# RMSNorm statistics: the cross-partition sum of squares moved from one fp32 matmul to a split pair of F32R matmuls

A Trainium2 kernel in raw Bass, reviewed for correctness before it was run.

## The reference

~~~python
import jax, jax.numpy as jnp
from jax import lax
import numpy as np
D_MODEL = 1024
BATCH = 1
SEQ = 512
DEPTH = 2
N_MIXERS = 2
MEM_LEN = 256
EPS = 1e-6
HG_HEADS = 8
HG_DIM = D_MODEL // HG_HEADS
HG_WIDTH = HG_HEADS * HG_DIM
HG_CHUNK = 64
GM_CHUNK = 128
GM_GROUPS = 8
GM_WIDTH = 2 * D_MODEL
GM_GROUP_DIM = GM_WIDTH // GM_GROUPS
XA_HEADS = 4
XA_DIM = D_MODEL // XA_HEADS
XA_WIDTH = XA_HEADS * XA_DIM
D_FF = 2816
N_HGRN = (DEPTH + 1) // 2
N_GMLP = DEPTH // 2
HG_IN = 4 * HG_WIDTH + XA_WIDTH
GM_IN = 2 * GM_WIDTH + XA_WIDTH
kernel_name = "hybrid_hgrn2_gmlp_memory_macaron"
def rmsnorm(x, g):
    xf = x.astype(jnp.float32)
    y = xf * lax.rsqrt(jnp.mean(xf * xf, axis=-1, keepdims=True) + EPS)
    return (y * g.astype(jnp.float32)).astype(x.dtype)
def layernorm(x, g, b):
    xf = x.astype(jnp.float32)
    mu = jnp.mean(xf, axis=-1, keepdims=True)
    xc = xf - mu
    y = xc * lax.rsqrt(jnp.mean(xc * xc, axis=-1, keepdims=True) + EPS)
    return (y * g.astype(jnp.float32) + b.astype(jnp.float32)).astype(x.dtype)
def swiglu_ffn(h, w_in, w_out):
    gate, up = jnp.split(h @ w_in, 2, axis=-1)
    return (jax.nn.silu(gate) * up) @ w_out
def memory_attention(zq, mem_k, mem_v):
    B, T, _ = zq.shape
    q = zq.reshape(B, T, XA_HEADS, XA_DIM)
    s = jnp.einsum('bthd,bmhd->bhtm', q, mem_k).astype(jnp.float32) * (XA_DIM ** -0.5)
    p = jax.nn.softmax(s, axis=-1).astype(mem_v.dtype)
    o = jnp.einsum('bhtm,bmhd->bthd', p, mem_v)
    return o.reshape(B, T, XA_WIDTH)
def hgrn2_recurrence(q, k, v, log_f):
    B, T, H, Dk = q.shape
    Dv = v.shape[-1]
    n = T // HG_CHUNK
    def to_chunks(a):
        return a.reshape(B, n, HG_CHUNK, H, a.shape[-1]).transpose(1, 0, 3, 2, 4)
    qc, kc, vc, lc = to_chunks(q), to_chunks(k), to_chunks(v), to_chunks(log_f)
    causal = jnp.tril(jnp.ones((HG_CHUNK, HG_CHUNK), dtype=bool))
    def step(S, inp):
        qn, kn, vn, ln = inp
        b = jnp.cumsum(ln, axis=2)
        b_last = b[:, :, -1:, :]
        q_dec = qn * jnp.exp(b)
        k_inv = kn * jnp.exp(-b)
        a = jnp.einsum('bhtk,bhsk->bhts', q_dec, k_inv)
        a = jnp.where(causal, a, 0.0)
        o = jnp.einsum('bhts,bhsv->bhtv', a, vn) + jnp.einsum('bhtk,bhkv->bhtv', q_dec, S)
        S_new = jnp.exp(b_last[:, :, 0, :])[..., None] * S + jnp.einsum(
            'bhsk,bhsv->bhkv', kn * jnp.exp(b_last - b), vn)
        return S_new, o
    S0 = jnp.zeros((B, H, Dk, Dv), jnp.float32)
    _, o = lax.scan(step, S0, (qc, kc, vc, lc))
    return o.transpose(1, 0, 3, 2, 4).reshape(B, T, H, Dv)
def hgrn2_mixer(zq, zf, zi, zg, lb, gnorm_g):
    B, T, _ = zq.shape
    shp = (B, T, HG_HEADS, HG_DIM)
    q = jax.nn.silu(zq.astype(jnp.float32)).reshape(shp)
    lbh = lb.astype(jnp.float32).reshape(HG_HEADS, HG_DIM)
    f = lbh + (1.0 - lbh) * jax.nn.sigmoid(zf.astype(jnp.float32).reshape(shp))
    k = 1.0 - f
    v = zi.astype(jnp.float32).reshape(shp)
    o = hgrn2_recurrence(q, k, v, jnp.log(f))
    o = rmsnorm(o, gnorm_g) * jax.nn.silu(zg.astype(jnp.float32).reshape(shp))
    return o.reshape(B, T, HG_WIDTH).astype(zq.dtype)
def chunked_spatial_gating(zu, zv, ln_g, ln_b, w_s, b_s):
    B, T, _ = zu.shape
    n = T // GM_CHUNK
    u = jax.nn.gelu(zu, approximate=False)
    v = layernorm(jax.nn.gelu(zv, approximate=False), ln_g, ln_b)
    vc = v.reshape(B, n, GM_CHUNK, GM_GROUPS, GM_GROUP_DIM)
    causal = jnp.tril(jnp.ones((GM_CHUNK, GM_CHUNK), dtype=bool))
    w = jnp.where(causal[None], w_s, 0.0).astype(v.dtype)
    mixed = jnp.einsum('gts,bnsgc->bntgc', w, vc) + b_s.T.astype(v.dtype)[None, None, :, :, None]
    return u * mixed.reshape(B, T, GM_WIDTH)
def setup_inputs(seed: int = 0) -> dict:
    key = jax.random.key(seed)
    ks = iter(jax.random.split(key, 32))
    def nrm(shape, scale):
        return jax.random.normal(next(ks), shape, jnp.float32) * scale
    def gain(shape):
        return 1.0 + nrm(shape, 0.05)
    return {
        "x": nrm((BATCH, SEQ, D_MODEL), 1.0),
        "mem": nrm((BATCH, MEM_LEN, D_MODEL), 1.0),
        "mem_norm": gain((D_MODEL,)),
        "lb_logits": nrm((DEPTH + 1, HG_WIDTH), 0.1),
        "ffn1_norm": gain((DEPTH, D_MODEL)),
        "ffn1_w_in": nrm((DEPTH, D_MODEL, 2 * D_FF), D_MODEL ** -0.5),
        "ffn1_w_out": nrm((DEPTH, D_FF, D_MODEL), D_FF ** -0.5),
        "mix_norm": gain((DEPTH, D_MODEL)),
        "mem_w_kv": nrm((DEPTH, D_MODEL, 2 * XA_WIDTH), D_MODEL ** -0.5),
        "hgrn_w_in": nrm((N_HGRN, D_MODEL, HG_IN), D_MODEL ** -0.5),
        "hgrn_gnorm": gain((N_HGRN, HG_DIM)),
        "hgrn_w_out": nrm((N_HGRN, HG_WIDTH + XA_WIDTH, D_MODEL), (HG_WIDTH + XA_WIDTH) ** -0.5),
        "gmlp_w_in": nrm((N_GMLP, D_MODEL, GM_IN), D_MODEL ** -0.5),
        "gmlp_ln_g": gain((N_GMLP, GM_WIDTH)),
        "gmlp_ln_b": nrm((N_GMLP, GM_WIDTH), 0.02),
        "gmlp_w_s": nrm((N_GMLP, GM_GROUPS, GM_CHUNK, GM_CHUNK), GM_CHUNK ** -0.5),
        "gmlp_b_s": 1.0 + nrm((N_GMLP, GM_GROUPS, GM_CHUNK), 0.1),
        "gmlp_w_out": nrm((N_GMLP, GM_WIDTH + XA_WIDTH, D_MODEL), (GM_WIDTH + XA_WIDTH) ** -0.5),
        "ffn2_norm": gain((DEPTH, D_MODEL)),
        "ffn2_w_in": nrm((DEPTH, D_MODEL, 2 * D_FF), D_MODEL ** -0.5),
        "ffn2_w_out": nrm((DEPTH, D_FF, D_MODEL), D_FF ** -0.5),
        "final_norm": gain((D_MODEL,)),
    }
def reference(x, mem, mem_norm, lb_logits, ffn1_norm, ffn1_w_in, ffn1_w_out, mix_norm, mem_w_kv,
              hgrn_w_in, hgrn_gnorm, hgrn_w_out, gmlp_w_in, gmlp_ln_g, gmlp_ln_b, gmlp_w_s, gmlp_b_s,
              gmlp_w_out, ffn2_norm, ffn2_w_in, ffn2_w_out, final_norm):
    B, T, _ = x.shape
    M = mem.shape[1]
    mem_n = rmsnorm(mem, mem_norm)
    lower_bounds = jnp.cumsum(jax.nn.softmax(lb_logits.astype(jnp.float32), axis=0), axis=0)
    for i in range(DEPTH):
        x = x + 0.5 * swiglu_ffn(rmsnorm(x, ffn1_norm[i]), ffn1_w_in[i], ffn1_w_out[i])
        h = rmsnorm(x, mix_norm[i])
        mk, mv = jnp.split(mem_n @ mem_w_kv[i], 2, axis=-1)
        mk = mk.reshape(B, M, XA_HEADS, XA_DIM)
        mv = mv.reshape(B, M, XA_HEADS, XA_DIM)
        j = i // N_MIXERS
        if i % N_MIXERS == 0:
            z = h @ hgrn_w_in[j]
            zq, zf, zi, zg, zx = jnp.split(z, [HG_WIDTH, 2 * HG_WIDTH, 3 * HG_WIDTH, 4 * HG_WIDTH], axis=-1)
            o_mix = hgrn2_mixer(zq, zf, zi, zg, lower_bounds[i], hgrn_gnorm[j])
            w_out = hgrn_w_out[j]
        else:
            z = h @ gmlp_w_in[j]
            zu, zv, zx = jnp.split(z, [GM_WIDTH, 2 * GM_WIDTH], axis=-1)
            o_mix = chunked_spatial_gating(zu, zv, gmlp_ln_g[j], gmlp_ln_b[j], gmlp_w_s[j], gmlp_b_s[j])
            w_out = gmlp_w_out[j]
        o_mem = memory_attention(zx, mk, mv)
        x = x + jnp.concatenate([o_mix, o_mem], axis=-1) @ w_out
        x = x + 0.5 * swiglu_ffn(rmsnorm(x, ffn2_norm[i]), ffn2_w_in[i], ffn2_w_out[i])
    return rmsnorm(x, final_norm)
_drawn_inputs = setup_inputs
def setup_inputs(seed=0):
    import zlib
    import numpy as np
    out = dict(_drawn_inputs(seed))
    spreads = {}
    factors = {'mem_norm': 8.0,
     'lb_logits': 49.357,
     'gmlp_ln_g': 18.53,
     'gmlp_ln_b': 46.871,
     'hgrn_gnorm': 5.54,
     'gmlp_b_s': 6.622,
     'ffn2_norm': 6.035}
    for name, (base, spread) in spreads.items():
        noise = np.random.default_rng([zlib.crc32(name.encode()), seed]).standard_normal(out[name].shape)
        drawn = base * np.exp(spread * noise) if base else spread * noise
        out[name] = __import__('jax').numpy.asarray(drawn.astype(out[name].dtype))
    for name, factor in factors.items():
        out[name] = (out[name] * factor).astype(out[name].dtype)
    return out
~~~

## The kernel before

This version passed the check below.

Parts that the change does not touch are left out, as marked.

~~~python
from contextlib import ExitStack
import numpy as np
import concourse.bass as bass
from concourse import mybir
from concourse.alu_op_type import AluOpType as ALU
F32 = mybir.dt.float32
F32R = mybir.dt.float32r
I32 = mybir.dt.int32
ACT = mybir.ActivationFunctionType
AX_X = mybir.AxisListType.X
P = 128
EPS = 1e-6
D = 1024
DB = D // P
T = 512
MEM = 256
MB = MEM // P
FF = 2816
FB = FF // P
HEADS = 8
CHUNK = 64
NCH = T // CHUNK
TB = T // P
GW = 2048
GB = GW // P
GROUPS = 8
XH = 4
XSCALE = 256 ** -0.5
KU = 8
KV_SHIFT = 16
LANES = 4
VECTORS = (("mem_norm", DB), ("ffn1_norm", 2 * DB), ("mix_norm", 2 * DB), ("ffn2_norm", 2 * DB),
           ("lb_logits", 3 * DB), ("hgrn_gnorm", 1), ("gmlp_ln_g", GB), ("gmlp_ln_b", GB))
ROWS = {}
# ... lines 35 to 38 left out
NROWS = _at
# ... lines 40 to 51 left out
def hybrid_trunk(nc, a, out):
# ... lines 53 to 59 left out
    LAST = len(phases) - 1
    HALF = LANES * P
    FINAL_LANES = 2 * (FB // 2)
# ... lines 63 to 69 left out
    OUT_ROWS = {"ffn_out": [(0, 0, 8), (8, 8, 8), (16, 16, FB - 16)],
                "hgrn_out": [(8, 16, 8), (0, 0, 8)],
                "gmlp_out": [(16, 16, 8), (0, 0, 8), (8, 8, 8)]}
    GAINS = [ROWS["ffn1_norm"], ROWS["mix_norm"], ROWS["ffn2_norm"],
             ROWS["ffn1_norm"] + DB, ROWS["mix_norm"] + DB, ROWS["ffn2_norm"] + DB]
    k_scratch = nc.dram_tensor("k_scratch", (16, P, MEM), F32).ap()
    v_scratch = nc.dram_tensor("v_scratch", (16, P, MEM), F32).ap()
    KV_QUADS = ("k", "k", "v", "v", "k", "k", "v", "v")
    def kv_turn_of(it):
        return KV_QUADS[:it].count(KV_QUADS[it])
    with ExitStack() as ctx:
        def sb(name, shape, dt=F32):
            return ctx.enter_context(nc.sbuf_tensor(name, shape, dt))
        sems = {}
        def sem(name):
            if name not in sems:
                sems[name] = ctx.enter_context(nc.semaphore(name))
            return sems[name]
        ident = sb("ident", [P, P])
        ones = sb("ones", [P, P])
        q_row = sb("q_row", [P, P])
        small = sb("small", [P, 96])
        x = sb("x", [P, DB, T])
        with nc.sbuf_tensor("raw", [P, LANES * KU * P + P], F32) as raw:
            pass
        w_lo = sb("w_lo", [P, LANES * KU * P + P], F32R)
        w_hi = sb("w_hi", [P, LANES * KU * P + P], F32R)
        def lane_of(buffer, q, j):
            at = KU * P * j + (KV_SHIFT if type(q) is int and q < kv.end_quad else 0)
            return buffer[:, at:at + KU * P].rearrange("p (k c) -> p k c", c=P)
        rstd = sb("rstd", [P, T])
        with nc.sbuf_tensor("sq_parts", [P, 2, T], F32R) as sq_parts:
            pass
        sq = sb("sq", [P, 2, T])
        tmp = sb("tmp", [P, 6, T])
        pair = sb("pair", [P, 2, T])
        bs_all = sb("bs_all", [P, GROUPS, P])
        with nc.sbuf_tensor("h_hi", [P, DB, T], F32R) as h_hi, nc.sbuf_tensor("h_lo", [P, DB, T], F32R) as h_lo:
            pass
        out_rows = sb("out_rows", [P, 2 * DB, T])[:, 0:DB, :].rearrange("p b t -> p (b t)").rearrange(
            "p (tb c) -> p tb c", tb=TB)
        with nc.sbuf_tensor("act_hi", [P, 24, T], F32R) as act_hi, nc.sbuf_tensor("act_lo", [P, 24, T], F32R) as act_lo:
            pass
        work = sb("work", [P, 48, T])
        ones_r = sb("ones_r", [P, P], F32R)
        vecs = sb("vecs", [P, NROWS])
        acc = [ctx.enter_context(nc.psum_tensor(f"acc{i}", [P, T], F32)) for i in range(LANES)]
        mix = [ctx.enter_context(nc.psum_tensor(f"mix{i}", [P, T], F32)) for i in range(4)]
        sq_sum, sq_one = sq[:, 0, :], sq[:, 1, :]
        mem_hi = act_hi[:, 0:4, :].rearrange("p b (k m) -> p (b k) m", k=2)
        mem_lo = act_lo[:, 0:4, :].rearrange("p b (k m) -> p (b k) m", k=2)
        mem_raw = work[:, 40:44, :].rearrange("p b t -> p (b t)").rearrange("p (mb c) -> p mb c", mb=MB)
        mem_junk = work[:, 36:38, :].rearrange("p b t -> p (b t)")
        x_raw = work[:, 16:24, :].rearrange("p b t -> p (b t)").rearrange("p (tb c) -> p tb c", tb=TB)
        vec_rows = work[:, 38, 0:P]
        def halves_at(b, n):
            return act_hi[:, b:b + n, :] if b < 24 else act_lo[:, b - 24:b - 24 + n, :]
        def f32(ap):
            return ap.bitcast(F32)
        def loop(eng, lo, hi, body):
            if hi - lo == 1:
                body(lo)
            else:
                with eng.Fori(lo, hi) as it:
                    body(it)
        def stand_alone(eng):
            eng.sem_inc(sem("wait_passed"), 1)
        def ahead(q, j):
            return (q, j + 2) if j + 2 < LANES else (q + 1, j - 2)
        def blocks_ahead(kind, r, g):
            rows = OUT_ROWS[kind]
            return rows[(r + (g >= 2)) % len(rows)][2]
        w_loaded = [sem(f"w_loaded{j}") for j in range(LANES)]
        w_hi_ready, w_lo_ready = sem("w_hi_ready"), sem("w_lo_ready")
        unit_done = sem("unit_done")
        acc_read = sem("acc_read")
        h_hi_ready, h_lo_ready = sem("h_hi_ready"), sem("h_lo_ready")
        sq_ready, sq_sum_ready = sem("sq_ready"), sem("sq_sum_ready")
        ss_done, var_ready, std_ready, rstd_ready = (sem("ss_done"), sem("var_ready"), sem("std_ready"),
                                                     sem("rstd_ready"))
        silu_done, prod_done, act_hi_ready, act_lo_ready = (sem("silu_done"), sem("prod_done"), sem("act_hi_ready"),
                                                            sem("act_lo_ready"))
        class Final:
            def __init__(self, phase):
                self.ph = phase
                self.gain = bs_all[:].rearrange("p g t -> p (g t)")
# ... lines 156 to 231 left out
            def first_scaled(self, act, tb):
                act.wait_ge(sem("final_rstd"), tb + 1)
                act.activation(self.rows(tb, 0), self.rows(tb, 0), ACT.Copy,
                               scale=self.rstd[:, tb:tb + 1]).then_inc(sem("rows_by_scalar"), 1)
            def vector(self, dve, lo):
# ... lines 237 to 250 left out
            def scalar(self, act, hi):
                act.preload_act_table(ACT.Sqrt)
                for lane in range(FINAL_LANES):
                    if 1 <= lane <= DB:
                        act.wait_ge(sem("x_back"), lane)
                        act.activation(out_rows[:, :, (lane - 1) * P:lane * P],
                                       mix[(lane - 1) % 2][:].rearrange("p (tb c) -> p tb c", tb=TB),
                                       ACT.Copy).then_inc(sem("x_by_token"), 1)
                    behind = lane - FB // 2
                    if behind in (1, 2):
# ... lines 261 to 284 left out
        class Attention:
# ... lines 286 to 308 left out
            def split_top(self, act, s):
                for what, h in self.split_of(s):
                    n = XH * self.layer + h
                    if what == "k":
                        act.wait_ge(sem("k_loaded"), 16 * (self.layer + 1))
                        if h >= 2:
                            act.wait_ge(sem("scores_done"), n - 1)
                        act.activation(self.k_hi[:, h % 2, :], self.k_raw[:, h, :], ACT.Copy).then_inc(sem("k_hi"), 1)
                    else:
                        act.wait_ge(sem("v_loaded"), 16 * (self.layer + 1))
                        if h >= 2:
                            act.wait_ge(sem("pv_done"), n - 1)
                        act.activation(self.v_hi[:, h % 2, :], self.v_raw[:, h, :], ACT.Copy).then_inc(sem("v_hi"), 1)
            def split_rest(self, dve, s):
                for what, h in self.split_of(s):
                    n = XH * self.layer + h
                    if what == "k":
                        dve.wait_ge(sem("k_hi"), n + 1)
                        dve.tensor_tensor(self.k_lo[:, h, :], self.k_raw[:, h, :], f32(self.k_hi[:, h % 2, :]),
                                          ALU.subtract).then_inc(sem("k_lo"), 1)
                    else:
                        dve.wait_ge(sem("v_hi"), n + 1)
                        dve.tensor_tensor(self.v_lo[:, h, :], self.v_raw[:, h, :], f32(self.v_hi[:, h % 2, :]),
                                          ALU.subtract).then_inc(sem("v_lo"), 1)
            def tensor(self, pe, s):
                if s % 2 == 0 and 0 <= (s - 4) // 2 < XH and s >= 4:
# ... lines 335 to 376 left out
            def vector(self, dve, s):
                if 1 <= s <= 2 * XH:
# ... lines 379 to 383 left out
                    dve.tensor_tensor(self.q_lo[:, u % 4, :], tmp[:, 4 + u % 2, :], f32(self.q_hi[:, u % 4, :]),
                                      ALU.subtract).then_inc(sem("q_lo"), 1)
                if s % 2 == 0 and s >= 4 and (s - 4) // 2 < XH:
                    n = XH * self.layer + (s - 4) // 2
                    for mb in range(MB):
                        dve.wait_ge(sem("pT_hi"), 2 * n + mb + 1)
                        dve.tensor_tensor(self.pT_lo[:, mb, :], mix[2 + mb][:], f32(self.pT_hi[:, mb, :]),
                                          ALU.subtract).then_inc(sem("pT_lo"), 1)
                if s % 2 == 1 and s >= 3 and (s - 3) // 2 < XH:
                    n = XH * self.layer + (s - 3) // 2
# ... lines 394 to 400 left out
                if s % 2 == 1 and s >= 5 and (s - 5) // 2 < XH:
                    h = (s - 5) // 2
                    n = XH * self.layer + h
                    for dv in range(2):
                        b = 16 + 2 * h + dv
                        dve.wait_ge(sem("o_mem_hi"), 2 * n + dv + 1)
                        dve.tensor_tensor(act_lo[:, b, :], mix[2 + dv][:], f32(act_hi[:, b, :]),
                                          ALU.subtract).then_inc(sem("o_mem_lo"), 1)
                if s % 2 == 1 and s >= 3 and (s - 3) // 2 < XH:
                    n = XH * self.layer + (s - 3) // 2
# ... lines 411 to 416 left out
            def scalar(self, act, s):
                if 1 <= s <= 2 * XH:
                    u = s - 1
                    act.wait_ge(acc_read, self.ph.g0 + u + 1)
                    if u >= 4:
                        act.wait_ge(sem("scores_done"), XH * self.layer + u // 2 - 1)
                    act.activation(self.q_hi[:, u % 4, :], tmp[:, 4 + u % 2, :], ACT.Copy).then_inc(sem("q_hi"), 1)
                if s % 2 == 1 and s >= 5 and (s - 5) // 2 < XH:
                    h = (s - 5) // 2
                    n = XH * self.layer + h
                    act.wait_ge(sem("pv_done"), n + 1)
                    for dv in range(2):
                        act.activation(act_hi[:, 16 + 2 * h + dv, :], mix[2 + dv][:],
                                       ACT.Copy).then_inc(sem("o_mem_hi"), 1)
                if s % 2 == 1 and s >= 3 and (s - 3) // 2 < XH:
                    h = (s - 3) // 2
# ... lines 433 to 440 left out
                if s % 2 == 0 and s >= 4 and (s - 4) // 2 < XH:
# ... lines 442 to 446 left out
                    for mb in range(MB):
                        act.activation(self.pT_hi[:, mb, :], mix[2 + mb][:], ACT.Copy).then_inc(sem("pT_hi"), 1)
        class Hgrn:
            def __init__(self, phase):
# ... lines 451 to 461 left out
            def tensor(self, pe, h, j, finish):
# ... lines 463 to 505 left out
                if j == 3:
                    pe.wait_ge(sem("o_sq_lo"), n + 1)
                    pe.matmul(mix[2][:], ones_r[:], self.sq_hi, start=True, stop=False)
                    pe.matmul(mix[2][:], ones_r[:], self.sq_lo, start=False, stop=True).then_inc(sem("oss_done"), 1)
            def unit_of(self, h, j):
                return LANES * (self.ph.q0 + 2 + h) + j
            def vector(self, dve, h, j, own, mixer, finish):
                n = h - 1
                if j == 0:
# ... lines 515 to 533 left out
                    if finish:
                        dve.wait_ge(sem("o_hi"), n)
                        dve.tensor_tensor(act_lo[:, h - 2, :], tmp[:, 4, :], f32(act_hi[:, h - 2, :]),
                                          ALU.subtract).then_inc(sem("o_lo"), 1)
                if j == 2:
                    if own:
# ... lines 540 to 561 left out
                if j == 3 and mixer:
                    dve.wait_ge(sem("o_sq_hi"), n + 1)
                    dve.tensor_tensor(self.sq_lo, tmp[:, 4, :], f32(self.sq_hi), ALU.subtract).then_inc(sem("o_sq_lo"), 1)
                if j == 3 and own:
                    dve.wait_ge(unit_done, self.unit_of(h, 3))
# ... lines 567 to 572 left out
                    dve.tensor_tensor(tmp[:, 2, :].rearrange("p (c t) -> p c t", t=CHUNK),
                                      b3[:, :, CHUNK - 1:CHUNK].to_broadcast([P, NCH, CHUNK]), b3,
                                      ALU.subtract).then_inc(sem("rest_ready"), 1)
                    dve.wait_ge(sem("eb_ready"), h + 1)
                    dve.tensor_copy(self.decay.rearrange("p (c o) -> p c o", o=1),
# ... lines 578 to 581 left out
            def scalar(self, act, h, j, own, mixer, finish):
                n = h - 1
                g_at = self.ph.g0 + 2 * XH + LANES * h
                if j == 0:
# ... lines 586 to 591 left out
                    if mixer:
                        act.wait_ge(acc_read, g_at)
                        act.activation(tmp[:, 3, :], tmp[:, 2, :], ACT.Exp, scale=-1.0).then_inc(sem("g_exp"), 1)
                        act.wait_ge(sem("g_exp"), n + 1)
                        act.activation(tmp[:, 3, :], tmp[:, 3, :], ACT.Identity, bias=ones[:, 0:1]).then_inc(sem("g_den"), 1)
                    if own:
                        act.wait_ge(acc_read, g_at + 1)
                        act.activation(tmp[:, 1, :], tmp[:, 0, :], ACT.Exp, scale=-1.0).then_inc(sem("q_exp"), 1)
                        act.wait_ge(sem("q_exp"), h + 1)
                        act.activation(tmp[:, 1, :], tmp[:, 1, :], ACT.Identity, bias=ones[:, 0:1]).then_inc(sem("q_den"), 1)
                    if mixer:
                        act.wait_ge(sem("v_turned"), n + 1)
                        act.activation(self.v_t, mix[3][:], ACT.Copy).then_inc(sem("v_t_ready"), 1)
                        act.wait_ge(sem("khat_turned"), n + 1)
                        act.activation(self.khat_t, mix[0][:], ACT.Copy).then_inc(sem("khat_t_ready"), 1)
                    if finish:
                        act.wait_ge(sem("o_gated"), n)
                        act.activation(act_hi[:, h - 2, :], tmp[:, 4, :], ACT.Copy).then_inc(sem("o_hi"), 1)
                if j == 2 and own:
                    act.wait_ge(acc_read, g_at + 2)
                    act.activation(tmp[:, 3, :], tmp[:, 2, :], ACT.Exp, scale=-1.0).then_inc(sem("f_exp"), 1)
                    act.wait_ge(sem("f_exp"), h + 1)
                    act.activation(tmp[:, 3, :], tmp[:, 3, :], ACT.Identity, bias=ones[:, 0:1]).then_inc(sem("f_den"), 1)
                    act.wait_ge(sem("f_ready"), h + 1)
                    act.activation(tmp[:, 2, :], tmp[:, 3, :], ACT.Ln).then_inc(sem("logf_ready"), 1)
                if j == 3:
                    if mixer:
# ... lines 619 to 624 left out
                        act.wait_ge(sem("o_squared"), n + 1)
                        act.activation(self.sq_hi, tmp[:, 4, :], ACT.Copy).then_inc(sem("o_sq_hi"), 1)
                    if own:
                        act.wait_ge(sem("b_ready"), h + 1)
# ... lines 629 to 660 left out
        class Gmlp:
# ... lines 662 to 764 left out
            def norm_vector(self, dve, bt, j):
# ... lines 766 to 770 left out
                for n in range(TB):
                    dve.tensor_scalar(tmp[:, 2 + j % 2, P * n:P * (n + 1)], work[:, m, P * n:P * (n + 1)],
                                      self.mean_var[:, n, 0:1], self.v_rstd[:, n:n + 1], ALU.subtract,
                                      ALU.mult).then_inc(sem("v_normed"), 1)
            def mix_tensor(self, pe, bt, j):
# ... lines 776 to 799 left out
            def rest_vector(self, dve, bt, j):
                m, t = LANES * bt + j, tmp[:, 4 + j % 2, :]
                dve.wait_ge(sem("mix_hi"), m + 1)
                dve.tensor_tensor(act_lo[:, m, :], t, f32(act_hi[:, m, :]), ALU.subtract).then_inc(sem("mix_lo"), 1)
            def mix_pool(self, pool, bt, j):
                m = LANES * bt + j
# ... lines 806 to 809 left out
            def mix_scalar(self, act, bt, j):
                m = LANES * bt + j
                act.wait_ge(sem("mix_prod"), m + 1)
                act.activation(act_hi[:, m, :], tmp[:, 4 + j % 2, :], ACT.Copy).then_inc(sem("mix_hi"), 1)
        v_stats_sb = sb("v_stats_sb", [P, TB, 4, 6])
        in_phases = [i for i, (kind, _) in enumerate(phases) if kind.endswith("_in")]
# ... lines 816 to 893 left out
        def _(pe):
# ... lines 895 to 952 left out
                    if first and j == 1:
                        turn_vectors()
                    if 2 <= LANES * it + j < DB + 2:
                        turn_x(LANES * it + j - 2)
            def v_quad(it):
                for j in range(LANES):
                    p, kh = j // 2, j % 2
                    if kh == 0:
                        if KV_QUADS[it - 1] == "k":
                            pe.wait_ge(acc_read, LANES * kv_turn_of(it - 1) + 2 * p + 2)
                        else:
                            pe.wait_ge(sem("v_staged"), LANES * kv_turn_of(it - 1) + 2 * p + 2)
                    pe.wait_ge(w_lo_ready, LANES * it + j + 1)
                    top = lane_of(w_hi, it, j).rearrange("p (k z) c -> p k (z c)", z=2)
                    rest = lane_of(w_lo, it, j).rearrange("p (k z) c -> p k (z c)", z=2)
                    for kk in range(4):
                        k = 4 * kh + kk
                        for mb in range(MB):
                            bank, toks = acc[2 * p + mb][:, 0:MEM], slice(mb * P, (mb + 1) * P)
                            pe.matmul(bank, mem_hi[:, k, toks], top[:, kk, :], start=(k == 0), stop=False)
                            pe.matmul(bank, mem_hi[:, k, toks], rest[:, kk, :], start=False, stop=False)
                            m = pe.matmul(bank, mem_lo[:, k, toks], top[:, kk, :], start=False, stop=(k == DB - 1))
                    m.then_inc(unit_done, 1)
                    if LANES * it + j < DB + 2:
                        turn_x(LANES * it + j - 2)
            for it, kind in enumerate(KV_QUADS):
                (k_quad if kind == "k" else v_quad)(it)
            h_parts = [(h_hi[:, k, :], h_lo[:, k, :]) for k in range(DB)]
            def in_unit(ph, s, it, j, first=False):
                def each(i):
                    pe.wait_ge(h_lo_ready, DB * s + i + 1)
                if first and s == 0:
                    pe.wait_ge(sem("v_staged"), 4 * LANES - 3 + j)
                pe.wait_ge(acc_read, ph.g0 + LANES * it + j - 3)
                unit(ph.q0 + it, j, h_parts, acc[j][:], True, True, each if first and j == 0 else None)
                if first and j == 0:
                    pe.wait_ge(sq_sum_ready, DB * (s + 1))
                    pe.matmul(mix[3][:], ones[:], sq_sum, start=True, stop=True).then_inc(ss_done, 1)
            s = n_ffn = 0
            for i, (kind, ph) in enumerate(phases):
                if kind == "ffn_in":
                    def body(it, first=False):
                        for j in range(LANES):
                            in_unit(ph, s, it, j, first)
                    body(0, first=True)
                    loop(pe, 1, FB // 2, body)
                elif kind == "hgrn_in":
                    att, hg = mixes[i]
                    for u in range(12):
                        in_unit(ph, s, u // LANES, u % LANES, first=(u == 0))
                        att.tensor(pe, u)
                    def body(h, finish=True):
                        for j in range(LANES):
                            in_unit(ph, s, 2 + h, j)
                            hg.tensor(pe, h, j, finish)
                    body(1, finish=False)
                    loop(pe, 2, HEADS, body)
                elif kind == "gmlp_in":
                    att, gm = mixes[i]
                    for u in range(12):
                        if u < 8:
                            in_unit(ph, s, u // LANES, u % LANES, first=(u == 0))
                        else:
                            gm.v_tensor(pe, 0, u - 8)
                        if u == 10:
                            gm.tok_turn(pe, s)
                        gm.setup_tensor(pe, u)
                        att.tensor(pe, u)
                    for vq in range(1, 4):
                        for j in range(LANES):
                            gm.v_tensor(pe, vq, j)
                    def u_unit(it, j):
                        if type(it) is int and it == 0:
                            pe.wait_ge(sem("v_gelu"), 3 * TB + j + 1)
# ... lines 1027 to 1073 left out
        def _(dve):
            def lo(q, j, nkb=KU):
                dve.wait_ge(w_hi_ready, LANES * q + j + 1)
                dve.tensor_tensor(lane_of(w_lo, q, j)[:, 0:nkb], lane_of(raw, q, j)[:, 0:nkb], f32(lane_of(w_hi, q, j)[:, 0:nkb]),
                                  ALU.subtract).then_inc(w_lo_ready, 1)
            dve.wait_ge(sem("vecs_turned"), 1)
            dve.tensor_copy(vecs[:, 0:DB], acc[2][:, 0:DB]).then_inc(sem("vecs_ready"), 1)
            dve.wait_ge(sem("vecs_ready"), 1)
            lo(0, 0)
            for kb in range(DB):
                g = ROWS["mem_norm"] + kb
                dve.wait_ge(sem("mem_hi_ready"), kb + 1)
                dve.scalar_tensor_tensor(mem_lo[:, kb, :], mix[kb % 4][:, (kb // 4) * MEM:(kb // 4 + 1) * MEM],
                                         vecs[:, g:g + 1], f32(mem_hi[:, kb, :]), ALU.mult,
                                         ALU.subtract).then_inc(sem("mem_lo_ready"), 1)
            lo(0, 1)
            mss = small[:, 60:62]
# ... lines 1091 to 1095 left out
            for mb in range(MB):
                dve.tensor_scalar(tmp[:, 5, mb * P:(mb + 1) * P], ones[:], mss[:, mb:mb + 1], None,
                                  ALU.mult).then_inc(sem("mem_rstd_wide"), 1)
            lo(0, 2)
# ... lines 1100 to 1106 left out
            def lower_bounds():
# ... lines 1108 to 1113 left out
                for i in range(3):
                    dve.tensor_tensor(e[i], lg[i], top, ALU.subtract).then_inc(sem("lb_shifted"), 1)
                dve.wait_ge(sem("lb_exp"), 1)
                dve.tensor_tensor(top, e[0], e[1], ALU.add).then_inc(sem("lb_step"), 1)
# ... lines 1118 to 1122 left out
                dve.tensor_tensor(small[:, 24:32], e[0], top, ALU.mult).then_inc(sem("lb_step"), 1)
                dve.wait_ge(sem("lb_step"), 6)
                dve.tensor_scalar(small[:, 32:40], small[:, 24:32], -1.0, 1.0, ALU.mult, ALU.add).then_inc(sem("lb_step"), 1)
                dve.wait_ge(sem("lb_step"), 7)
            def h_rest(s, m_):
                g = GAINS[s] + m_
                dve.wait_ge(h_hi_ready, DB * s + m_ + 1)
                dve.scalar_tensor_tensor(h_lo[:, m_, :], x[:, m_, :], vecs[:, bass.ds(g, 1)], f32(h_hi[:, m_, :]),
                                         ALU.mult, ALU.subtract).then_inc(h_lo_ready, 1)
            def kv_quad(it):
                first, turn = it == 0, kv_turn_of(it)
                def take(j):
                    if KV_QUADS[it] == "k":
                        dve.wait_ge(unit_done, LANES * it + j + 1)
                        if turn:
                            dve.wait_ge(sem(f"k_stored{j}"), 16 * turn)
                        dve.tensor_tensor(tmp[:, j, 0:MEM], acc[j][:, 0:MEM], rstd[:, 0:MEM], ALU.mult).then_inc(acc_read, 1)
                    if 2 <= LANES * it + j < DB + 2:
                        take_x(LANES * it + j - 2)
                for j in range(LANES):
                    if first and j == 1:
                        lo(0, 3)
                    if j:
                        take(j - 1)
                    if j == 2 and it:
                        h_rest(0, it - 1)
                    if j == 3 and it == DB - 1:
                        h_rest(0, it)
                    if not (first and j < 2):
                        lo(*ahead(it, j))
                take(3)
            for it in range(len(KV_QUADS)):
                kv_quad(it)
                if it == 1:
                    lower_bounds()
            def norm_stats(s):
                dve.wait_ge(ss_done, s + 1)
                dve.tensor_scalar(rstd[:], mix[3][:], 1.0 / D, EPS, ALU.mult, ALU.add).then_inc(var_ready, 1)
                dve.wait_ge(std_ready, s + 1)
                dve.reciprocal(rstd[:], rstd[:]).then_inc(rstd_ready, 1)
                dve.wait_ge(rstd_ready, s + 1)
            s = n_ffn = 0
            for i, (kind, ph) in enumerate(phases):
                if kind == "ffn_in":
                    if i == 0:
                        for j in range(LANES):
                            dve.wait_ge(sem(f"k_stored{j}"), 16 * 4)
                            dve.wait_ge(sem(f"mv_stored{j}"), 16 * 4)
                    def body(it, first=False):
                        f0 = FB * n_ffn + 2 * it
                        def gate(j):
                            dve.wait_ge(unit_done, LANES * (ph.q0 + it) + j + 1)
                            dve.tensor_tensor(tmp[:, j, :], acc[j][:], rstd[:], ALU.mult).then_inc(acc_read, 1)
                        def up(j):
                            gate(j)
                            dve.wait_ge(acc_read, ph.g0 + LANES * it + j + 1)
                            dve.wait_ge(silu_done, f0 + j // 2 + 1)
                            dve.tensor_tensor(tmp[:, j, :], tmp[:, j, :], tmp[:, j - 1, :], ALU.mult).then_inc(prod_done, 1)
                        def rest(j):
                            f = 2 * it + j // 2
                            dve.wait_ge(act_hi_ready, f0 + j // 2 + 1)
                            dve.tensor_tensor(act_lo[:, f, :], tmp[:, j, :], f32(act_hi[:, f, :]),
                                              ALU.subtract).then_inc(act_lo_ready, 1)
                        lo(ph.q0 + it, 2)
                        if first:
                            norm_stats(s)
                        gate(0)
                        lo(ph.q0 + it, 3)
                        up(1)
                        lo(ph.q0 + it + 1, 0)
                        rest(1)
                        gate(2)
                        lo(ph.q0 + it + 1, 1)
# ... lines 1196 to 1305 left out
        def _(act):
            act.dma_start(vec_rows[0:DB, :], a["mem_norm"].rearrange("(r c) -> r c", c=P)).then_inc(sem("gain_loaded"), 16)
            act.preload_act_table(ACT.Sqrt)
            def hi(q, j, nkb=KU):
                act.wait_ge(w_loaded[j], 16 * (q + 1))
                act.activation(lane_of(w_hi, q, j)[:, 0:nkb], lane_of(raw, q, j)[:, 0:nkb], ACT.Copy).then_inc(w_hi_ready, 1)
            hi(0, 0)
            act.wait_ge(sem("vecs_ready"), 1)
            for kb in range(DB):
                g = ROWS["mem_norm"] + kb
                act.wait_ge(sem("mem_turned"), min(kb, 3) + 1)
                if kb >= 4:
                    act.wait_ge(sem("mem_lo_ready"), kb - 3)
                act.activation(mem_hi[:, kb, :], mix[kb % 4][:, (kb // 4) * MEM:(kb // 4 + 1) * MEM], ACT.Copy,
                               scale=vecs[:, g:g + 1]).then_inc(sem("mem_hi_ready"), 1)
            hi(0, 1)
# ... lines 1322 to 1328 left out
            def h_top(s, m_, source, count):
                g = GAINS[s] + m_
                act.wait_ge(source, count)
                act.activation(h_hi[:, m_, :], x[:, m_, :], ACT.Copy, scale=vecs[:, bass.ds(g, 1)]).then_inc(h_hi_ready, 1)
            def take_v(it, p):
                turn = kv_turn_of(it)
                act.wait_ge(unit_done, LANES * it + 2 * p + 2)
                for mb in range(MB):
                    at = 2 * p + mb
                    if turn:
                        act.wait_ge(sem(f"mv_stored{at}"), 16 * turn)
                    act.activation(tmp[:, at, MEM:2 * MEM], acc[at][:, 0:MEM], ACT.Copy,
                                   scale=small[:, 60 + mb:61 + mb]).then_inc(sem("v_staged"), 1)
            for it, kind in enumerate(KV_QUADS):
                for j in range(LANES):
                    if it == 0 and j == 1:
                        hi(0, 3)
                    if it == 2 and j == 0:
                        act.wait_ge(sem("lb_shifted"), 3)
                        act.activation(small[:, 72:96], small[:, 72:96], ACT.Exp).then_inc(sem("lb_exp"), 1)
                        act.wait_ge(sem("mem_rstd"), 1)
                    if j == 2 and it == DB - 1:
                        h_top(0, it, sem("x_ready"), it + 1)
                    if j == 1:
                        if it:
                            if it == 1:
                                act.wait_ge(sem("vecs_ready"), 2)
                            h_top(0, it - 1, sem("x_ready"), it)
                        if it and KV_QUADS[it - 1] == "v":
                            take_v(it - 1, 1)
                    if j == 3 and kind == "v":
                        take_v(it, 0)
                    if not (it == 0 and j == 1):
                        hi(*ahead(it, j))
            take_v(len(KV_QUADS) - 1, 1)
            def root(s):
                act.wait_ge(var_ready, s + 1)
                act.activation(rstd[:], rstd[:], ACT.Sqrt).then_inc(std_ready, 1)
            s = n_ffn = 0
            for i, (kind, ph) in enumerate(phases):
                if kind == "ffn_in":
                    def body(it, first=False):
                        f0 = FB * n_ffn + 2 * it
                        def silu(j):
                            act.wait_ge(acc_read, ph.g0 + LANES * it + j + 1)
                            act.activation(tmp[:, j, :], tmp[:, j, :], ACT.Silu).then_inc(silu_done, 1)
                        def top(j):
                            act.wait_ge(prod_done, f0 + j // 2 + 1)
                            act.activation(act_hi[:, 2 * it + j // 2, :], tmp[:, j, :], ACT.Copy).then_inc(act_hi_ready, 1)
                        hi(ph.q0 + it, 2)
                        if first:
                            root(s)
                        silu(0)
                        hi(ph.q0 + it, 3)
                        top(1)
                        hi(ph.q0 + it + 1, 0)
                        silu(2)
                        hi(ph.q0 + it + 1, 1)
                        top(3)
                    body(0, first=True)
                    loop(act, 1, FB // 2, body)
                elif kind == "hgrn_in":
                    att, hg = mixes[i]
                    for u in range(12):
                        if u == 1:
                            root(s)
                            act.preload_act_table_set("natural_log_exp_and_others")
                        att.scalar(act, u)
                        if u >= 8:
                            hg.scalar(act, 0, u - 8, True, False, False)
                        hi(*ahead(ph.q0 + u // LANES, u % LANES))
                        att.split_top(act, u)
                    def body(h, finish=True):
# ... lines 1402 to 1485 left out
        def _(pool):
            pool.memset(ident[:], 0.0).then_inc(sem("consts"), 1)
            pool.memset(ones[:], 1.0).then_inc(sem("consts"), 1)
            pool.memset(f32(ones_r[:]), 1.0).then_inc(sem("consts"), 1)
            pool.wait_ge(sem("consts"), 3)
            pool.affine_select(out=ident[:], in_=ident[:], compare_op=ALU.not_equal, fill=1.0, base=0,
# ... lines 1492 to 1501 left out
            pool.memset(restart, 1.0).then_inc(sem("masks"), 1)
            pool.memset(sq_sum, 0.0).then_inc(sem("masks"), 1)
            pool.wait_ge(sem("masks"), 3)
            m4 = mask.rearrange("p (n t) -> p n t", n=TB)
# ... lines 1506 to 1512 left out
            def squares(s, m_, source, count):
                pool.wait_ge(source, count)
                if not (type(m_) is int and m_ == 0 and s == 0):
                    pool.wait_ge(sq_sum_ready, DB * s + m_)
                pool.tensor_tensor(sq_one, x[:, m_, :], x[:, m_, :], ALU.mult).then_inc(sq_ready, 1)
                pool.wait_ge(sq_ready, DB * s + m_ + 1)
                pool.tensor_tensor(sq_sum, sq_sum, sq_one, ALU.add).then_inc(sq_sum_ready, 1)
            def store_k(it, j):
                n = LANES * kv_turn_of(it) + j
# ... lines 1522 to 1535 left out
            for i, (kind, ph) in enumerate(phases):
# ... lines 1537 to 1559 left out
                elif not kind.endswith("_in"):
                    if kind == "hgrn_out":
                        mixes[in_phases[4]][1].setup_pool(pool)
                    s += 1
                    pool.wait_ge(ss_done, s)
                    pool.wait_ge(sem("sq_zeroed"), s - 1) if s > 1 else None
                    if kind == "gmlp_out":
                        pool.wait_ge(sem("mix_lo"), GB)
                    pool.memset(sq_sum, 0.0).then_inc(sem("sq_zeroed"), 1)
                    pool.wait_ge(sem("sq_zeroed"), s)
                    def body(it):
# ... lines 1571 to 1574 left out
_INS = ["x", "mem", "mem_norm", "lb_logits", "ffn1_norm", "ffn1_w_in", "ffn1_w_out", "mix_norm", "mem_w_kv",
        "hgrn_w_in", "hgrn_gnorm", "hgrn_w_out", "gmlp_w_in", "gmlp_ln_g", "gmlp_ln_b", "gmlp_w_s", "gmlp_b_s",
        "gmlp_w_out", "ffn2_norm", "ffn2_w_in", "ffn2_w_out", "final_norm"]
_OUTS = [((1, T, D), "float32")]
def kernel(**inputs):
# ... lines 1580 to 1583 left out
    for name in _INS:
        arr = np.ascontiguousarray(inputs[name])
        arrays[f"in_{name}_dram"] = arr
        args[name] = nc.dram_tensor(f"in_{name}_dram", arr.shape, mybir.dt.from_np(arr.dtype),
                                    kind="ExternalInput").ap()
    outs = []
    for i, (shape, dtype) in enumerate(_OUTS):
        dt = mybir.dt.from_np(np.dtype(dtype))
        outs.append(nc.dram_tensor(f"out_{i}_dram", shape, dt, kind="ExternalOutput").ap())
# ... lines 1593 to 1596 left out
~~~

## The change

The sum of squares behind the RMSNorm ahead of each `_in` phase was reduced over partitions by one fp32 matmul of `ones` with `sq_sum`. The change has ScalarE round the running sum to F32R and VectorE form the remainder. TensorE then accumulates both parts against `ones_r` in `mix[3]`. The aim is to replace a slow fp32 matmul by two F32R ones while keeping near-fp32 accuracy, with two new semaphores for the hand-offs.

~~~diff
--- before.py
+++ after.py
@@ -115,8 +115,9 @@
         vecs = sb("vecs", [P, NROWS])
         acc = [ctx.enter_context(nc.psum_tensor(f"acc{i}", [P, T], F32)) for i in range(LANES)]
         mix = [ctx.enter_context(nc.psum_tensor(f"mix{i}", [P, T], F32)) for i in range(4)]
         sq_sum, sq_one = sq[:, 0, :], sq[:, 1, :]
+        sum_hi, sum_lo = sq_parts[:, 0, :], sq_parts[:, 1, :]
         mem_hi = act_hi[:, 0:4, :].rearrange("p b (k m) -> p (b k) m", k=2)
         mem_lo = act_lo[:, 0:4, :].rearrange("p b (k m) -> p (b k) m", k=2)
         mem_raw = work[:, 40:44, :].rearrange("p b t -> p (b t)").rearrange("p (mb c) -> p mb c", mb=MB)
         mem_junk = work[:, 36:38, :].rearrange("p b t -> p (b t)")
@@ -985,10 +986,11 @@
                     pe.wait_ge(sem("v_staged"), 4 * LANES - 3 + j)
                 pe.wait_ge(acc_read, ph.g0 + LANES * it + j - 3)
                 unit(ph.q0 + it, j, h_parts, acc[j][:], True, True, each if first and j == 0 else None)
                 if first and j == 0:
-                    pe.wait_ge(sq_sum_ready, DB * (s + 1))
-                    pe.matmul(mix[3][:], ones[:], sq_sum, start=True, stop=True).then_inc(ss_done, 1)
+                    pe.wait_ge(sem("sum_lo"), s + 1)
+                    pe.matmul(mix[3][:], ones_r[:], sum_hi, start=True, stop=False)
+                    pe.matmul(mix[3][:], ones_r[:], sum_lo, start=False, stop=True).then_inc(ss_done, 1)
             s = n_ffn = 0
             for i, (kind, ph) in enumerate(phases):
                 if kind == "ffn_in":
                     def body(it, first=False):
@@ -1155,8 +1157,10 @@
                 kv_quad(it)
                 if it == 1:
                     lower_bounds()
             def norm_stats(s):
+                dve.wait_ge(sem("sum_hi"), s + 1)
+                dve.tensor_tensor(sum_lo, sq_sum, f32(sum_hi), ALU.subtract).then_inc(sem("sum_lo"), 1)
                 dve.wait_ge(ss_done, s + 1)
                 dve.tensor_scalar(rstd[:], mix[3][:], 1.0 / D, EPS, ALU.mult, ALU.add).then_inc(var_ready, 1)
                 dve.wait_ge(std_ready, s + 1)
                 dve.reciprocal(rstd[:], rstd[:]).then_inc(rstd_ready, 1)
@@ -1361,8 +1365,10 @@
                     if not (it == 0 and j == 1):
                         hi(*ahead(it, j))
             take_v(len(KV_QUADS) - 1, 1)
             def root(s):
+                act.wait_ge(sq_sum_ready, DB * (s + 1))
+                act.activation(sum_hi, sq_sum, ACT.Copy).then_inc(sem("sum_hi"), 1)
                 act.wait_ge(var_ready, s + 1)
                 act.activation(rstd[:], rstd[:], ACT.Sqrt).then_inc(std_ready, 1)
             s = n_ffn = 0
             for i, (kind, ph) in enumerate(phases):
~~~

## The check

The check is the build for the chip, then a run in the instruction-level simulator with its race detector on. The run must end, and the outputs must be finite and agree with the reference within bounds. The ways it can end:

A. it passes
B. a data race: two accesses to the same memory (SBUF, PSUM or DRAM) that nothing orders, a PSUM bank conflict among them
C. a semaphore race: a wait that different increments can meet, or an increment or clear that is not ordered with a wait and can change what the wait sees
D. deadlock or hang: instructions wait on each other for ever, whether the build finds the cycle, the simulator stops, or the run times out
E. NaN or inf turns up in an output or on the way
F. wrong values: finite, but they differ from the reference by more than the check allows
G. a read of memory that was never written or still holds another tile's data, or an access out of bounds
H. the build refuses the kernel: no space, an operand or instruction that the hardware rules do not allow, or a check of the builder such as low-precision accumulation
I. the chip stops the program with an error

## The review, before the run

**Least trusted place: the storage of `sum_hi` and `sum_lo`.** `sq_parts` is allocated in a `with ... pass` block and released. `sq = sb("sq", [P, 2, T])` then takes the same bytes, in the idiom by which `raw` shares with `w_lo`. So `sum_hi` lies on `sq_sum` and `sum_lo` lies on `sq_one`.
- `act.activation(sum_hi, sq_sum, ACT.Copy)` therefore rounds the running sum in place.
- `dve.tensor_tensor(sum_lo, sq_sum, f32(sum_hi), ALU.subtract)` then subtracts memory from itself and gives exact zeros.
- The second matmul adds nothing, so the statistic is a single F32R pass. `raw`/`w_lo` avoids this because the high part goes elsewhere and only the remainder is written in place.

**Size of the loss.** The width of F32R is not stated. Assume about 11 to 12 kept mantissa bits.
- Each partition's sum then has an rms relative error near 1e-4 or less.
- `ones_r` adds 128 such sums, all positive and of similar size. With rounding to nearest, the total is off by about 1e-4/11, or 1e-5.
- The square root halves that, so `rstd` is off by about 5e-6 per token.
- Truncation would instead bias `rstd` by up to about 1e-4.
- The scaled `ffn2_norm` roughly doubles a relative error through gate times up. The final norm removes a common scale.
- Output error should be a few 1e-5 at most under rounding. That probably fits the bounds, though a very tight bound would refuse it.

**Races on `sq`.**
- Pool's last add increments `sq_sum_ready`, and ACT waits `DB * (s + 1)` before its in-place write.
- DVE waits `sum_hi` at `s + 1`, and PE waits `sum_lo` at `s + 1`. The write over `sq_one` is ordered behind Pool's last read through ACT.
- Pool's later `memset(sq_sum)` waits `ss_done`, which sits on the second matmul. TensorE finishes matmuls in program order (Trainium skill, "TensorE: Matmul & The Clock Gate"), so both reads are over.
- The HGRN squares are written after `root`, which waits `var_ready` and so follows `ss_done`.

**`mix[3]`.** The pair is `start=True, stop=False` then `start=False, stop=True` on the same 512 fp32 columns, which is one bank. No other matmul is issued between them. The old ordering through `sq_sum_ready` still holds transitively.

**`ones_r`.** Pool fills it and passes `pool.wait_ge(sem("consts"), 3)` before any square, so its first use at s = 0 is ordered.

**Counts.** `sum_hi`, `sum_lo` and `ss_done` each rise by one per norm, from one engine, outside every `Fori`. Waits use the Python integer `s`.

**Deadlock.** PE now blocks at the end of unit 0 until ACT reaches `root` and DVE reaches `norm_stats`.
- FFN: before those calls there is only `hi(ph.q0 + it, 2)` and `lo(ph.q0 + it, 2)`, and in the first FFN phase DVE's waits on `k_stored` and `mv_stored`. None of these needs PE beyond unit 0.
- HGRN: `root` comes at u = 1. At u = 0, `att.scalar` does nothing, and the first `split_top` heads do not wait on PE.
- `unit_done` for unit 0 is issued before the new wait.
- GMLP: `gm.setup_tensor(pe, u)` follows the blocked `in_unit`. If ACT or DVE consumed its step-0 output before their norm calls, there would be a cycle. That code is not shown, so some risk remains.

**Legality.** An F32R write by ACT Copy, an F32R subtract on DVE, and `ones_r` as the stationary operand of a 512-column F32R matmul all appear already in the HGRN square path. `Copy` is in every activation table set (Trainium skill, "ScalarE: Activation LUTs"), so running it before `Sqrt` is sound. Both operands are fully written and finite.

The split does not do what its lines say, but averaging over 128 partitions should keep the error small.

Chances: A 55%, B 3%, C 1%, D 9%, E 1%, F 27%, G 1%, H 3%, I 0%.
Forecast: A

## The result

The version read memory that it had not written, or went out of bounds.

~~~text
RuntimeError: Attempt to read data for sbuf tensor sq (id: 16) accessed memory that's potentially conflicting with
  - sq_parts (line 101, 
~~~

## The repair

A later version passed the same check. Against the failing version:

~~~diff
--- before.py
+++ after.py
@@ -110,19 +110,19 @@
             "p (tb c) -> p tb c", tb=TB)
         with nc.sbuf_tensor("act_hi", [P, 24, T], F32R) as act_hi, nc.sbuf_tensor("act_lo", [P, 24, T], F32R) as act_lo:
             pass
         work = sb("work", [P, 48, T])
         ones_r = sb("ones_r", [P, P], F32R)
         vecs = sb("vecs", [P, NROWS])
         acc = [ctx.enter_context(nc.psum_tensor(f"acc{i}", [P, T], F32)) for i in range(LANES)]
         mix = [ctx.enter_context(nc.psum_tensor(f"mix{i}", [P, T], F32)) for i in range(4)]
         sq_sum, sq_one = sq[:, 0, :], sq[:, 1, :]
-        sum_hi, sum_lo = sq_parts[:, 0, :], sq_parts[:, 1, :]
+        sum_lo, sum_hi = sq_parts[:, 0, :], sq_parts[:, 1, :]
         mem_hi = act_hi[:, 0:4, :].rearrange("p b (k m) -> p (b k) m", k=2)
         mem_lo = act_lo[:, 0:4, :].rearrange("p b (k m) -> p (b k) m", k=2)
         mem_raw = work[:, 40:44, :].rearrange("p b t -> p (b t)").rearrange("p (mb c) -> p mb c", mb=MB)
         mem_junk = work[:, 36:38, :].rearrange("p b t -> p (b t)")
         x_raw = work[:, 16:24, :].rearrange("p b t -> p (b t)").rearrange("p (tb c) -> p tb c", tb=TB)
         vec_rows = work[:, 38, 0:P]
         def halves_at(b, n):
             return act_hi[:, b:b + n, :] if b < 24 else act_lo[:, b - 24:b - 24 + n, :]
         def f32(ap):
~~~

## Why

**The fault.** `sq_parts` is allocated in a `with` block that only passes, so its space is released. `sq = sb("sq", [P, 2, T])` then takes the same bytes. The tool message confirms the overlap by naming `sq` and `sq_parts` as conflicting. The change added:

`sum_hi, sum_lo = sq_parts[:, 0, :], sq_parts[:, 1, :]`

With `sq_sum, sq_one = sq[:, 0, :], sq[:, 1, :]`, this puts `sum_hi` on `sq_sum` and `sum_lo` on `sq_one`.

**Order of events at the first norm, s = 0.**
1. Pool's last add increments `sq_sum_ready` to `DB`. Slot 0 of the shared bytes holds the sum, written through `sq`.
2. ScalarE passes `act.wait_ge(sq_sum_ready, DB * (s + 1))` and runs `act.activation(sum_hi, sq_sum, ACT.Copy)`. It reads slot 0 through `sq` and writes slot 0 through `sq_parts`. The bytes now belong to `sq_parts`.
3. VectorE passes `dve.wait_ge(sem("sum_hi"), s + 1)` and runs `dve.tensor_tensor(sum_lo, sq_sum, f32(sum_hi), ALU.subtract)`. It reads slot 0 through `sq`, whose data is gone.

The third step is the read that fits the simulator's refusal: "Attempt to read data for sbuf tensor sq (id: 16) accessed memory that's potentially conflicting with", followed by `sq_parts`. The order of the two instructions is sound. What is wrong is that the high part overwrites an operand that is needed once more.

**The repair.** Its one changed line swaps the slots:

`sum_lo, sum_hi = sq_parts[:, 0, :], sq_parts[:, 1, :]`

- `sum_hi` now lands on `sq_one`. That slot is dead by then, because Pool's last add, which reads it, is the instruction that makes `sq_sum_ready` reach `DB * (s + 1)`.
- The subtract reads `sq_sum` while slot 0 still belongs to `sq`, reads `sum_hi` from slot 1, and writes `sum_lo` over `sq_sum`. This is the last read of the sum.
- Before Pool reads either slot again, it rewrites slot 0 by `pool.memset(sq_sum, 0.0)` and slot 1 by the next product into `sq_one`, both after `ss_done`.

This is the discipline of `raw` and `w_lo`: the high part goes elsewhere, and only the remainder is written over its source.

The repair cures the fault and does more than quiet the check, since the subtract now has two different operands and a real remainder. The waits, the two matmuls and the semaphore counts were not changed.

**What pins the instruction.** The message is cut off and names no instruction. The repaired version still writes both slots through `sq_parts` on every norm, still rewrites its source inside one instruction, and passes. In the code as printed, the only read of `sq` that the swap frees from an earlier overwrite is the subtract's read of `sq_sum`.

**Not settled.** How many bits F32R keeps is not stated. Whether the output would have met its bounds with a zero remainder was not run.

## On a chip

By the code, the fault would do quiet harm on a chip: the subtract would read the rounded sum as both operands, `sum_lo` would be zero, and the statistic would keep only the precision of one F32R pass. The refusal itself comes from the simulator's tracking of which tensor owns the bytes; nothing shown says that a chip would object. The size of the loss, and whether it would matter, is not run.

## The review in hindsight

The review found the cause and chose another letter. It wrote that `sum_hi` lies on `sq_sum`, that the copy rounds the sum in place, and that the subtract "then subtracts memory from itself and gives exact zeros". It then went on to "Size of the loss", weighed that read for its numerics and its ordering, and left G at 1%.

The unchecked assumption was that a read through `sq`, after a write through `sq_parts`, would simply return the new bytes. The two names are separate allocations over one range, so the read asks for data of a tensor that has been overwritten.

The review's own comparison already held the evidence. It noted that `raw`/`w_lo` avoids the subtraction of memory from itself because "the high part goes elsewhere and only the remainder is written in place". In that pattern no instruction shown reads the old name between the write through the new name and the next load of the old name. Listing the accesses to slot 0 in order shows the break: read `sq`, write `sq_parts`, read `sq`. The checks of ordering, bank use and counts were consistent with the later passing version, which kept those lines.

## What to carry to other kernels

Where two tensors are laid over the same bytes, list the accesses to each slot in order, with the tensor name each one uses. After the first write through the new name, the simulator can refuse a read through the old name until the old name has been written again.

In a split into high part and remainder, the source is needed twice, so the high part must not be written over the source, and nothing may overwrite the source before the subtract that forms the remainder has read it. Correct semaphores do not help here, because the read can be perfectly ordered and still come after its data has been replaced.
